# Windowed attention and HGRN recurrence layer with gated, normalised merge

A Trainium2 kernel in raw Bass, and a series of changes to it. Each change is traced through the code, then its result is given.

The kernel takes the tokens in three groups of 704 columns, and ACT, DVE and PE each walk the step list that `steps(g)` builds, acting on the kinds that concern them. Weights pass through eight SBUF slots, `w_unit`; in group 0 ACT makes the high half of each unit and DVE the low half, except that GpSimd makes the low halves of the first six, and the units listed in `KEEP` are stored in the DRAM tensor `w_parts`, from which later groups reload them. The remaining 14 gate blocks are computed as 49 products named in `OPS`, whose operands are formed anew in each group from raw loads, with tensors such as `t_hi` and `t_lo` as the split activation side. PE multiplies in three passes into eight PSUM banks, whose uses `PLAN` numbers ahead of time. Counted semaphores such as `w_high`, `w_split`, `t_high`, `raw_in` and the bank pairs `full` and `read` order the engines.

## The inputs

The reference program's inputs, by name, type and shape:

~~~text
x_prompt: float32 [1, 2048, 1024]
x_sample: float32 [1, 64, 1024]
cache_attn_k: float32 [1, 1, 128, 2, 64]
cache_attn_v: float32 [1, 1, 128, 2, 64]
state_hgrn: float32 [1, 1, 4, 128, 128]
norm_gain: float32 [1, 1024]
w_in: float32 [1, 1024, 5376]
attn_sinks: float32 [1, 8]
hgrn_lb_logits: float32 [2, 512]
hgrn_norm_gain: float32 [1, 512]
w_branch_a: float32 [1, 512, 1024]
w_branch_b: float32 [1, 512, 1024]
w_out: float32 [1, 1024, 1024]
final_norm_gain: float32 [1024]
~~~

## The kernel

This version passes the check below. Parts that the changes do not touch are left out, as marked.

~~~python
from collections import deque
from contextlib import ExitStack
import concourse.mybir as mybir
F32 = mybir.dt.float32
F32R = mybir.dt.float32r
BF16 = mybir.dt.bfloat16
I32 = mybir.dt.int32
ACT = mybir.ActivationFunctionType
ALU = mybir.AluOpType
AX = mybir.AxisListType
P = 128
D_MODEL = 1024
SEQ, DEC_SEQ = 2048, 64
CHUNK = 64
EPS = 1e-6
NEG_INF = -1e30
WINDOW = 128
HEAD_DIM = 64
A_KV = 2
A_GROUP = 4
ATTN_SCALE = HEAD_DIM ** -0.5
ROPE_DIM = HEAD_DIM // 4
ROPE_THETA = 500000.0
PAST_LEN = 512
B_HEADS = 4
CHUNKS = (SEQ + DEC_SEQ) // CHUNK
GROUPS = 3
NCH = CHUNKS // GROUPS
T = NCH * CHUNK
SUBS = [(0, 5), (5, NCH)]
HALF = max(b - a for a, b in SUBS) * CHUNK
KT = D_MODEL // P
TILES = [(i * P, min(P, T - i * P)) for i in range((T + P - 1) // P)]
NT = len(TILES)
MERGES = D_MODEL // P
START = 16
HT = T // 2
FIRST_PAIRS = 1
GATES = [f"{n}{j}" for n in ("ma", "mb") for j in range(MERGES)]
PLAIN = (["ak", "av", "bf0"] + [f"aq{j}" for j in range(A_GROUP)]
         + [f"{n}{h}" for h in range(B_HEADS) for n in ("bf", "bq", "bi", "bg")][1:]
         + [f"ag{j}" for j in range(A_GROUP)] + GATES[:2 * FIRST_PAIRS])
MIXED = GATES[2 * FIRST_PAIRS:]
BLOCKS = (PLAIN + MIXED + [f"wab{j}" for j in range(MERGES)]
          + [f"wo{j}" for j in range(MERGES)])
NB, NP = len(BLOCKS), len(PLAIN)
BLOCK = {n: b for b, n in enumerate(BLOCKS)}
FIRST = 3
PAIRS = len(MIXED) // 2
OPS = []
for pair in range(PAIRS):
    OPS += [("a11", pair)] + [("s4", pair - 1)] * (pair > 0)
    OPS += [(n, pair) for n in ("a12", "s3", "a22", "s2", "s1")]
OPS.append(("s4", PAIRS - 1))
NO = len(OPS)
OP = {o: n for n, o in enumerate(OPS)}
OP_BANK = {"a11": 0, "a12": 0, "a22": 1, "s3": 2, "s2": 3, "s1": 4, "s4": 4}
AHEAD = 4
FINISH_AFTER = [OP[o] for o in (("a12", 0), ("s3", 0), ("s2", 0), ("a12", 1),
                                ("s4", 1), ("a12", 2), ("a12", 2), ("s3", 2))]
HALVES = 8
NAMES = ([(b, i) for b in range(NP) for i in range(2)] + [(o, 0) for o in OPS]
         + [(b, i) for b in range(NP + len(MIXED), NB) for i in range(2)])
UNITS = len(NAMES)
LOW_FROM = 2 * FIRST
PART = {n: u for u, n in enumerate(NAMES)}
def ring():
    order, held = deque(range(HALVES)), {}
    loads, place, older, nth, raw, below = [0] * HALVES, {}, {}, {}, [], []
    for g in range(GROUPS):
        for name in NAMES:
            if name == (OPS[0], 0):
                raw.append([order.popleft() for _ in range(3)])
                below.append([held[h] for h in raw[g]])
            if name == (BLOCK["wab0"], 0):
                order.extendleft(reversed(raw[g]))
                for i, h in enumerate(raw[g]):
                    held[h] = f"raw_{i + 1}"
            h = order.popleft()
            order.append(h)
            u = g, *name
            place[u], older[u], held[h] = h, held.get(h), u
            if g and not (name[0] in OP) or name[0] not in OP:
                loads[h] += 1
                nth[u] = loads[h]
    return place, older, nth, raw, below
PLACE, OLDER, NTH, RAW, BELOW_RAW = ring()
MADE = {(g, *name) for g in range(GROUPS) for name in NAMES if g == 0 or name[0] in OP}
KEEP = [name for name in NAMES if name[0] not in OP]
KEPT = {}
for n in KEEP:
    KEPT[0, *n] = 1 + sum(PLACE[u] == PLACE[0, *n] for u in KEPT)
def split_no(g, n):
    return n + 1 if g == 0 else UNITS + (g - 1) * NO + n - 2 * NP + 1
X_STEPS = {0: [("x_square", 0, 0)], 1: [("x_square", 1, 0)], 2: [("x_sum", 0, 0)],
           **{3 + q: [("x_split", 0, q)] for q in range(4)},
           7: [("x_sum", 1, 0)], **{8 + q: [("x_split", 1, q)] for q in range(4)}}
X_ALL = ([("x_square", 0, 0), ("x_sum", 0, 0), ("x_square", 1, 0)] + [("x_split", 0, q) for q in range(4)]
         + [("x_sum", 1, 0)] + [("x_split", 1, q) for q in range(4)])
OUT = ([(j, s) for j in range(KT // 2) for s in range(2)] + [(j, s) for s in range(2) for j in range(KT // 2, KT)])
SQUARES = len(OUT) - 2
def lows_after(step):
    kind, a, s = step
    if kind == "evac":
        b = BLOCK[a] + 2
        late = a in ("av", "bf0")
        names = [(b, i) for i in range(2) if (s == 1 if late else i == s)] if FIRST <= b < NP else []
        names += {("ma0", 1): [(OPS[0], 0), (OPS[1], 0)], ("ma1", 1): [(OPS[2], 0), (OPS[3], 0)]}.get((a, s), [])
    elif step == ("t_low", 3, 0):
        names = [(OPS[4], 0)]
    elif kind == "prod":
        names = [(OPS[a + 4], 0)] if 1 <= a < NO - 4 else []
        names += [(BLOCK["wab0"], i) for i in range(2) if a == NO - 2]
    elif kind == "refill":
        names = [(BLOCK["wab1"], i) for i in range(2)]
    elif (kind, s) in (("ya", 1), ("yb", 0)):
        names = [(BLOCK[f"wab{a}"] + 2, int(kind == "yb"))]
    elif kind == "out" and a < MERGES - 2:
        names = [(BLOCK[f"wo{a}"] + 2, i) for i in range(2) if (i == s if a < KT // 2 else s == 0)]
    else:
        names = []
    return [PART[n] for n in names if PART[n] >= LOW_FROM]
def steps(g):
    last, out = g == GROUPS - 1, []
    def block(n):
        return [(kind, n, s) for s in range(2) for kind in ("proj", "evac")]
    hgrn = [["kend_t0", "kend_t1"], ["v_t0", "v_t1"], ["scores_b0", "scores_b1"], ["update0"],
            [], ["read_out0", "read_out1"], [], ["sum_sq0", "sum_sq1"]]
    def recurrence(n, h):
        return [(k[:-1], h, int(k[-1])) for k in hgrn[n]] if h >= 0 else []
    out += [(kind, n, s) for s in range(2) for n in ("ak", "av", "bf0") for kind in ("proj", "evac")]
    if g:
        out[4:4] = [("y_sum", 1, g - 1)]
        out[7:7] = [("y_back", 1, g - 1)]
    for n in ["aq0", "aq1"]:
        out += block(n)
    out += [("v_win", r, 0) for r in range(3)] + [("k_win", 0, 0)]
    for n in ["aq2", "aq3"]:
        out += block(n)
    heads = [(f"{n}{h}", s) for h in range(B_HEADS) for n in ("bf", "bq", "bi", "bg") for s in range(2)]
    for n, half in list(enumerate(heads))[2:]:
        h, i, k = n // 8, n % 8, (n - 2) // 2
        out.append(("proj", *half))
        chunk = [("attend", k - 2, 0)] if n % 2 else [("probs_t", k - 2, 0), ("scores", k, 0)]
        parts = [[t for t in chunk if 0 <= t[1] < NCH], [("evac", *half)], recurrence(i, h - 1)]
        order = {0: (2, 0, 1), 3: (0, 1, 2)}.get(i, (0, 2, 1))
        out += [t for j in order for t in parts[j]]
        if n % 2 == 0:
            out += [(kind, c, 0) for kind, c in (("softmax", k), ("normalise", k - 1)) if 0 <= c < NCH]
        if i == 4:
            out.append(("keys", h, 0))
        if i == 0 and h >= 2:
            out.append(("finish", h - 2, 0))
        if h == B_HEADS - 1:
            out += {6: [("t_mix", 0, 0), ("t_mix", 1, 0)], 7: [("t_mix", 2, 0)]}.get(i, [])
    gates = [(f"ag{j}", s) for j in range(A_GROUP) for s in range(2)]
    for n, half in enumerate(gates):
        parts = [("evac", *half)], recurrence(n, B_HEADS - 1)
        out += [("proj", *half)] + (parts[1] + parts[0] if n == 1 else parts[0] + parts[1])
        if n == 4:
            out.append(("finish", B_HEADS - 2, 0))
        if n >= 5:
            out.append(("t_high", n - 5, 0))
    def prep(*ops):
        return [("prep", n, 0) for n in ops if n < NO]
    firsts = PLAIN[NP - 2 * FIRST_PAIRS:]
    for n, half in enumerate((m, s) for m in firsts for s in range(2)):
        out += [("proj", *half), ("evac", *half)]
        if n == 2 * len(firsts) - 4:
            out += prep(0, 1)
        out += {0: [("t_low", 0, 0)], 1: [("t_low", 1, 0), ("t_low", 2, 0)]}.get(n, [])
        if n == 2 * len(firsts) - 2:
            out += prep(2, 3)
    out += [("t_last", 0, 0), ("prod", 0, 0)] + prep(4) + [("t_low", 3, 0)]
    for n in range(1, NO):
        out += ([("prod", n, 0)] + prep(n + AHEAD))[::1 if OPS[n][0] == "a11" else -1]
        out += [("finish_part", B_HEADS - 1, k) for k, at in enumerate(FINISH_AFTER) if at == n]
        out += {NO - 3: [("fetch", 0, 0)], NO - 1: [("fetch", 1, 0), ("refill", 0, 0)]}.get(n, [])
    for j in range(MERGES):
        out += [(n, j, s) for n in ("ya", "yb") for s in range(2)]
    for n, (j, s) in enumerate(OUT):
        if not last:
            out += X_STEPS.get(n, [])
        out.append(("out", j, s))
        if (j, s) == (KT - 3, 1):
            out += [("y_sum", 0, g), ("y_back", 0, g)]
    if last:
        out += [("y_sum", 1, g), ("y_back", 1, g)]
    out = [t for step in out for t in [step] + [("low", u, 0) for u in lows_after(step) if (g, *NAMES[u]) in MADE]]
    return out
def banks(step):
    kind, a, b = step
    return {"v_win": [7 - a], "k_win": [4], "scores": [3, 4], "probs_t": [5], "attend": [6],
            "kend_t": [7 - b], "v_t": [7 - b], "scores_b": [7 - 2 * b], "update": [3, 4, 5, 6, 7],
            "read_out": [7 - b], "sum_sq": [7 - 2 * b], "x_sum": [6 + a],
            "y_sum": [3 + a]}.get(kind, [])
def plan(g, count):
    count, use, proj = list(count), {}, 2 * g
    place = {}
    for s in steps(g):
        if s[0] in ("proj", "ya", "yb", "out"):
            bs, proj = [proj % 3], proj + 1
        elif s[0] == "prod":
            bs = [OP_BANK[OPS[s[1]][0]]]
        else:
            bs = banks(s) if s[0] != "evac" else []
        place[s] = bs
        for b in bs:
            use[s, b] = count[b]
            count[b] += 1
    return use, place, count
PLAN = []
for group in range(GROUPS):
    PLAN.append(plan(group, PLAN[-1][2] if PLAN else [int(b in (6, 7)) for b in range(8)]))
UPDATE_BANKS = {5: [0, 2], 3: [4, 6], 4: [1, 3, 5, 7], 7: [8, 10], 6: [9]}
UPDATE_BANK = {c: b for b, cs in UPDATE_BANKS.items() for c in cs}
def program(nc, x_t, w, cache_k, cache_v, state, norm_gain, sinks, lb_logits, hgrn_gain, final_gain,
            rope_cos, rope_sin, causal, identity, first_mask, keep_state,
            y, win_k, win_v, state_first, state_last):
    ctx = ExitStack()
    base = (nc.sbuf_base + 31) // 32 * 32
    top = [base]
    def sb(name, shape, dt=F32, at=None):
        size = 2 if dt == BF16 else 4
        for n in shape[1:]:
            size *= n
        size = (size + 31) // 32 * 32
        if at is None:
            at = top[0]
            top[0] += size
        return nc.alloc_sbuf_tensor_at(name, shape, dt, offset=at), at, at + size
    def own(name, shape, dt=F32, at=None):
        return sb(name, shape, dt, at)[0]
    x_hi = own("x_hi", [P, KT, T], F32R)
    x_lo, at_x_lo, _ = sb("x_lo", [P, KT, T], F32R)
# ... lines 236 to 246 left out
    for h in range(HALVES):
        t, at, end = sb(f"w_unit{h}", [P, 2, KT // 2, P], F32R)
        w_unit.append(t)
        w_at.append(at)
        w_raw.append(own(f"w_raw{h}", [P, KT // 2, P], F32, (at + end) // 2))
    raws = [[own(f"raw_{i + 1}_{g}", [P, KT, P], F32, w_at[h]) for i, h in enumerate(RAW[g])] for g in range(len(RAW))]
    parts = nc.dram_tensor("w_parts", (UNITS, P, 2, KT // 2, P), F32).ap()
    ident, ones = own("ident", [P, P]), own("ones", [P, P])
# ... lines 255 to 273 left out
    f, at_f, _ = sb("f", [P, T + 1])
    prod = own("prod", [P, T])
    sq, at_sq, _ = sb("sq", [P, T])
    sq_lo = own("sq_lo", [P, T], F32R, at_sq)
# ... lines 278 to 312 left out
    pb = [nc.alloc_psum_tensor(f"bank{b}", [P, 512], F32) for b in range(8)]
    full = [nc.alloc_semaphore(f"bank{b}_full") for b in range(8)]
    read = [nc.alloc_semaphore(f"bank{b}_read") for b in range(8)]
# ... lines 316 to 329 left out
    s_made = sem("s_made")
    t_back, t_made, t_high, t_split, t_one_low = (sem("t_back"), sem("t_made"), sem("t_high"), sem("t_split"),
                                                  sem("t_one_low"))
    sq_high, sq_split = sem("sq_high"), sem("sq_split")
# ... lines 334 to 347 left out
    def use(g, last, step, b):
        if g is None:
            return 0
        return PLAN[g][0][step, b]
    def wait_full(eng, g, last, step, b):
        eng.wait_ge(full[b], use(g, last, step, b) + 1)
    def wait_read(eng, g, last, step, b):
        eng.wait_ge(read[b], START + use(g, last, step, b) + 1)
    def wait_block_read(eng, g, last, name):
        halves = [("proj", name, s) for s in range(2)]
        if bank_of(g, halves[0]) != bank_of(g, halves[1]):
            wait_read(eng, g, last, halves[0], bank_of(g, halves[0]))
        wait_read(eng, g, last, halves[1], bank_of(g, halves[1]))
    def wait_bank_free(eng, g, last, step, b):
        eng.wait_ge(read[b], START + use(g, last, step, b))
    def bank_of(g, step):
        return PLAN[g][1][step][0]
    def sub(s):
        return SUBS[s][0] * CHUNK, SUBS[s][1] * CHUNK
    def wait_used(eng, u):
        g, name, i = u
        last = g == GROUPS - 1
        if name in OP:
            step = ("prod", OP[name], 0)
        elif BLOCKS[name].startswith("wo"):
            step = ("out", int(BLOCKS[name][2:]), 1)
        elif BLOCKS[name].startswith("wab"):
            step = ("ya" if i == 0 else "yb", int(BLOCKS[name][3:]), 1)
        else:
            step = ("proj", BLOCKS[name], 1)
        wait_full(eng, g, last, step, bank_of(g, step))
    def wait_kept(eng, u):
        if u in KEPT:
            eng.wait_ge(w_kept[PLACE[u]], 16 * KEPT[u])
    def wait_op_done(eng, g, last, n):
        step = ("prod", n, 0)
        wait_full(eng, g, last, step, bank_of(g, step))
    def wait_ring(eng, g, n):
        u = OLDER[g, OPS[n], 0]
        wait_used(eng, u)
        wait_kept(eng, u)
    def high_of(u):
        return w_unit[PLACE[u]][:, 0]
    def low_of(u):
        return w_unit[PLACE[u]][:, 1]
    def op_source(g, n):
        raw_1, raw_2, raw_3 = raws[g]
        return {"a11": raw_1[:, 0:4, :], "a12": raw_1[:, 4:8, :], "a22": raw_2[:, 4:8, :], "s1": raw_3[:, 0:4, :],
                "s4": raw_3[:, 4:8, :]}.get(OPS[n][0], w_raw[PLACE[g, OPS[n], 0]][:])
    def wait_op_split(eng, g, op, p):
        eng.wait_ge(w_split, split_no(g, PART[(op, p), 0]))
    def groups(eng, body):
        for g in range(GROUPS):
            body(g, g == GROUPS - 1)
    def first_square(s, q):
        n = sub(s)[1] - sub(s)[0]
        tile, i = [[(x_sq, 0), (x_sq, 1), (x_acc, 1), (x_acc, 0)], [(x_sq, 0), (x_sq, 1), (x_acc, 1), (x_sq, 0)]][s][q]
        return tile[:, i, :, 0:n]
    def add_squares(eng, s, gn):
        n = sub(s)[1] - sub(s)[0]
        v = x_acc[:, s, :, 0:n]
        for q in range(1, 4):
            eng.wait_ge(x_squared[s], 4 * gn + q + 1)
            eng.tensor_tensor(v, v, x_sq[:, (3 * s + q - 1) % 2, :, 0:n], ALU.add).then_inc(x_added[s], 1)
            eng.wait_ge(x_added[s], 3 * gn + q)
        eng.tensor_tensor(v[:, 0], v[:, 0], v[:, 1], ALU.add).then_inc(x_summed[s], 1)
    block = ctx.enter_context(nc.Block())
    @block.sync
    def _(sp):
        def free(v):
            wait_used(sp, v)
            wait_kept(sp, v)
        def load_unit(g, name, i):
            u = g, name, i
            v, h = OLDER[u], PLACE[u]
            if v in ("raw_1", "raw_2"):
                at = g
                sp.wait_ge(s_made, 4 * PAIRS * (at + 1))
                wait_op_split(sp, at, "a22", PAIRS - 1)
            elif v == "raw_3":
                wait_op_split(sp, g, "s4", PAIRS - 1)
            elif v:
                free(v)
            if g:
                sp.dma_start(w_unit[h][:].bitcast(F32), parts[PART[name, i]]).then_inc(w_landed[h], 16)
            else:
                sp.dma_start(w_raw[h][:], w[name, :, 4 * i:4 * i + 4, :]).then_inc(w_landed[h], 16)
        def load_block(g, b):
            for i in range(2):
                load_unit(g, b, i)
        def load_pair(g, p):
            b = NP + 2 * p
            raw_1, raw_2, _ = raws[g]
            if p == 0:
                for u in BELOW_RAW[g]:
                    free(u)
            else:
                sp.wait_ge(s_made, 4 * (PAIRS * g + p))
                wait_op_split(sp, g, "a22", p - 1)
            sp.dma_start(raw_1[:, 0:4, :], w[b, :, 0:4, :]).then_inc(raw_in[0], 16)
            sp.dma_start(raw_1[:, 4:8, :], w[b, :, 4:8, :]).then_inc(raw_in[1], 16)
            sp.dma_start(raw_2[:, 0:4, :], w[b + 1, :, 0:4, :]).then_inc(raw_in[2], 16)
            sp.dma_start(raw_2[:, 4:8, :], w[b + 1, :, 4:8, :]).then_inc(raw_in[3], 16)
        def load_tables(g):
            sp.dma_start(cos[:], rope_cos[g]).then_inc(rope_in, 16)
            sp.dma_start(sin[:], rope_sin[g]).then_inc(rope_in, 16)
        def fetch_x(g, s):
            lo, hi = sub(s)
            for q in range(4):
                k = slice(2 * q, 2 * q + 2)
                sp.dma_start(x_raw[:, k, lo:hi], x_t[g, :, k, lo:hi]).then_inc(x_landed[s][q], 16)
        def store_y(g, s):
            lo, hi = sub(s)
            for q in range(4):
                k = slice(2 * q, 2 * q + 2)
                sp.wait_ge(y_made, 8 * g + 4 * s + q + 1)
                sp.dma_start(y[g, :, k, lo:hi], res[:, k, lo:hi]).then_inc(y_out, 16)
        fetch_x(0, 0)
        sp.dma_start(gain[:], norm_gain).then_inc(gain_in, 16)
        load_block(0, 0)
        fetch_x(0, 1)
        load_block(0, 1)
        load_block(0, 2)
        for t, a in ((carry_k, cache_k), (carry_v, cache_v), (ident, identity), (caus, causal),
                     (gain_b, hgrn_gain), (sink, sinks), (carry_s, state), (fgain, final_gain)):
            sp.dma_start(t[:], a).then_inc(consts_in, 16)
        load_block(0, 3)
        load_tables(0)
        def body(g, last):
            sp.wait_ge(row_max, START + NCH * g)
            sp.dma_start(amask[:], first_mask[g]).then_inc(flags_in, 16)
            sp.wait_ge(last_made, START + B_HEADS * g)
            sp.dma_start(keep[:], keep_state[g]).then_inc(flags_in, 16)
            for b in range(HALVES // 2, NP):
                load_block(g, b)
                if g and b == HALVES // 2 + 1:
                    store_y(g - 1, 1)
            for p in range(PAIRS):
                load_pair(g, p)
            for j in range(MERGES):
                load_block(g, BLOCK[f"wab{j}"])
                if j == 3 and not last:
                    fetch_x(g + 1, 0)
                    fetch_x(g + 1, 1)
                    load_tables(g + 1)
            for i in range(KT):
                load_block(g, BLOCK[f"wo{i}"])
                if i == 3:
                    s = ("yb", MERGES - 1, 1)
                    wait_full(sp, g, last, s, bank_of(g, s))
                    for q in range(4):
                        k = slice(2 * q, 2 * q + 2)
                        sp.dma_start(res[:, k, :], x_t[g, :, k, :]).then_inc(res_in[q], 16)
            if not last:
                for b in range(HALVES // 2 - 1):
                    load_block(g + 1, b)
            store_y(g, 0)
            if not last:
                load_block(g + 1, HALVES // 2 - 1)
            else:
                store_y(g, 1)
        groups(sp, body)
        sp.wait_ge(y_out, START + 16 * 8 * GROUPS)
        sp.wait_ge(windows_out, 16 * 4 * GROUPS)
        sp.wait_ge(first_out, START + 16 * B_HEADS * GROUPS)
        sp.wait_ge(last_out, START + 16 * B_HEADS * GROUPS)
    @block.gpsimd
    def _(pool):
        for signal in (*read, raw_free, f_used, finished, merged, gated_a, first_out, last_out, y_out,
                       row_max, last_made, q_roped):
            pool.sem_inc(signal, START)
        def low(name, i):
            u = 0, name, i
            pool.wait_ge(w_high, PART[name, i] + 1)
            pool.tensor_tensor(low_of(u), w_raw[PLACE[u]][:], high_of(u).bitcast(F32),
                               ALU.subtract).then_inc(w_split, 1)
        def x_back(dst, k, t):
            v = slice(4 * k, 4 * k + 4), slice(HT * t, HT * t + HT)
            pool.tensor_tensor(dst, x_hi[:, v[0], v[1]].bitcast(F32), x_lo[:, v[0], v[1]].bitcast(F32),
                               ALU.add).then_inc(t_back, 1)
        def body(g, last):
            for name in NAMES:
                if name == (BLOCK["ag0"], 1):
                    wait_read(pool, g, last, ("attend", NCH - 1, 0), 6)
                    pool.wait_ge(windows_out, 16 * 4 * (g + 1))
                    pool.wait_ge(f_used, START + B_HEADS * (g + 1))
                    x_back(t_sum[:, 2], 1, 1)
                    x_back(t_top[:, 0], 0, 1)
                if name == (BLOCK["wo3"], 1) and not last:
                    add_squares(pool, 1, g + 1)
        for i in range(2):
            low(0, i)
        pool.sem_inc(x_added[1], 3)
        pool.sem_inc(x_summed[1], 1)
        for b in range(1, FIRST):
            for i in range(2):
                low(b, i)
        groups(pool, body)
    @block.scalar
    def _(act):
        kept = [0]
        def keep_to(part):
            while kept[0] < len(KEEP) and PART[KEEP[kept[0]]] <= part:
                n = PART[KEEP[kept[0]]]
                h = PLACE[0, *NAMES[n]]
                act.wait_ge(w_split, n + 1)
                act.dma_start(parts[n], w_unit[h][:].bitcast(F32)).then_inc(w_kept[h], 16)
                kept[0] += 1
        def high(b):
            for i in range(2):
                u = 0, b, i
                act.wait_ge(w_landed[PLACE[u]], 16 * NTH[u])
                act.activation(high_of(u), w_raw[PLACE[u]][:], ACT.Copy).then_inc(w_high, 1)
        def op_high(g, n):
            op, p = OPS[n]
            wait_ring(act, g, n)
            if op in ("a11", "a12", "a22"):
                act.wait_ge(raw_in[{"a11": 0, "a12": 1, "a22": 3}[op]], 16 * (PAIRS * g + p + 1))
            else:
                act.wait_ge(s_made, 4 * (PAIRS * g + p) + (1 if op == "s3" else 4))
            act.activation(high_of((g, OPS[n], 0)), op_source(g, n), ACT.Copy).then_inc(w_high, 1)
            if g == 0:
                keep_to(PART[OPS[n], 0] - 2)
        def prepare_x(step, g, gn, last):
            kind, s, _ = step
            lo, hi = sub(s)
            n = hi - lo
            def times_gain(q):
                act.wait_ge(x_squared[s], 4 * gn + q + 1)
                for kt in (2 * q, 2 * q + 1):
                    v = x_raw[:, kt, lo:hi]
                    ins = act.activation(v, v, ACT.Copy, scale=gain[:, kt:kt + 1])
                ins.then_inc(x_gained, 1)
# ... lines 581 to 624 left out
        def body(g, last):
            def ahead(n):
                b = BLOCK[n] + 2
                if g == 0 and FIRST <= b < NB and (b < NP or BLOCK[n] >= NP):
                    high(b)
                    keep_to(PART[b, 0] - 2)
                elif g == 0 and b >= NB:
                    keep_to(PART[BLOCK[n] + 1, 1] if BLOCK[n] + 1 < NB else UNITS - 1)
            for step in steps(g):
# ... lines 634 to 694 left out
                elif kind == "k_win":
# ... lines 696 to 699 left out
                    wait_read(act, g, last, ("v_win", 2, 0), 5)
                    for i, c in enumerate((0, NCH - 1)):
                        act.dma_start(win_k[g, i], k_win[:, i, :]).then_inc(windows_out, 16)
                        act.dma_start(win_v[g, i], v_win[:, c, :]).then_inc(windows_out, 16)
# ... lines 704 to 753 left out
                elif kind == "sum_sq":
# ... lines 755 to 757 left out
                    act.activation(rs[:, lo:hi], pb[b][:, 0:hi - lo], ACT.Sqrt, scale=1.0 / P,
                                   bias=eps[:]).then_inc(read[b], 1)
                elif kind == "t_high":
                    act.wait_ge(t_made, 4 * g + (4 if a else 2))
                    act.activation(t_hi[:, a], t_sum[:, a], ACT.Copy).then_inc(t_high, 1)
                elif kind == "t_last":
                    done = ("proj", PLAIN[-1], 1)
                    wait_full(act, g, last, done, bank_of(g, done))
                    act.activation(x_hi[:, 0:4, HT:T], t_one[:], ACT.Copy).then_inc(t_high, 1)
                elif kind == "prep":
                    op_high(g, a)
                elif kind == "fetch":
                    if g == 0:
                        high(BLOCK[f"wab{a}"])
                        keep_to(PART[BLOCK[f"wab{a}"], 0] - 2)
                elif kind == "prod":
                    op, p = OPS[a]
                    bank = bank_of(g, step)
                    q = p + FIRST_PAIRS
                    br, j = q // 4, 2 * (q % 4)
                    if op == "a11":
                        wait_full(act, g, last, step, bank)
                        if q == 4:
                            act.wait_ge(finished, START + B_HEADS * (g + 1))
                        act.activation(u_sum[:, p % 2, :], pb[bank][:, 0:HT], ACT.Copy).then_inc(read[bank], 1)
                    elif op == "a12":
                        wait_full(act, g, last, step, bank)
                        act.activation(sig[:, br, j, 0:HT], pb[bank][:, 0:HT], ACT.Sigmoid).then_inc(read[bank], 1)
                    elif op in ("s2", "s1", "s4"):
                        mixed = ("prod", OP["a22", p], 0) if op == "s2" else step
                        wait_read(act, g, last, mixed, bank_of(g, mixed))
                        v = sig[:, br, j, HT:T] if op == "s4" else sig[:, br, j + 1, (HT if op == "s1" else 0):][:, 0:HT]
                        act.activation(v, v, ACT.Sigmoid).then_inc(gates_made, 1)
                elif kind == "ya" and s == 0:
# ... lines 792 to 815 left out
    def _(dve):
        links = [0]
        def link(ins):
            links[0] += 1
            ins.then_inc(dve_step, 1)
            dve.wait_ge(dve_step, links[0])
# ... lines 822 to 836 left out
                def x_low(q):
                    k = slice(2 * q, 2 * q + 2)
                    dve.wait_ge(x_high, 8 * gn + 4 * s + q + 1)
                    dve.tensor_tensor(x_lo[:, k, lo:hi], x_raw[:, k, lo:hi], x_hi[:, k, lo:hi].bitcast(F32),
                                      ALU.subtract).then_inc(x_split, 1)
# ... lines 842 to 877 left out
        link(dve.tensor_scalar(neg_sink[:], sink[:], -1.0, None, ALU.mult))
        def low(g, n):
            name, i = NAMES[n]
            u = g, name, i
            if (g, n) == (0, LOW_FROM):
                dve.wait_ge(w_split, LOW_FROM)
            dve.wait_ge(w_high, split_no(g, n))
            source = op_source(g, OP[name]) if name in OP else w_raw[PLACE[u]][:]
            dve.tensor_tensor(low_of(u), source, high_of(u).bitcast(F32), ALU.subtract).then_inc(w_split, 1)
        def split(hi, lo, val):
            link(dve.tensor_copy(hi, val))
            return dve.tensor_tensor(lo, val, hi.bitcast(F32), ALU.subtract)
        def add_out_squares(g, n):
            lo, hi = sub(OUT[n][1])
            dve.wait_ge(y_squared, len(OUT) * g + n + 1)
            dve.wait_ge(y_added, SQUARES * g + n - 2)
            dve.tensor_tensor(y_acc[:, lo:hi], y_acc[:, lo:hi], y_sq[:, n % 2, 0:hi - lo],
                              ALU.add).then_inc(y_added, 1)
        def rotate(dst, first):
            v = "p (c t) -> p c t"
            link(dve.tensor_tensor(dst, raw[:].rearrange(v, t=CHUNK), cos[:].rearrange(v, t=CHUNK), ALU.mult))
            link(dve.stream_shuffle(swap[:], raw[:], [i ^ (ROPE_DIM // 2) for i in range(32)]))
            dve.tensor_tensor(swap[:], swap[:], sin[:], ALU.mult).then_inc(raw_free, 1)
            dve.wait_ge(raw_free, START + first)
            return dve.tensor_tensor(dst, dst, swap[:].rearrange(v, t=CHUNK), ALU.add)
        def body(g, last):
            dve.sem_clear(dve_step)
            links[0] = 0
            for step in steps(g):
                kind, a, s = step
                if kind == "evac":
# ... lines 909 to 930 left out
                    elif n == "bf" and s == 1:
# ... lines 932 to 937 left out
                        link(dve.memset(f[:, 0:T + 1:CHUNK], 0.0))
                        link(dve.tensor_tensor_scan(prod[:], f[:, 0:T], start_f[:], 0.0, ALU.mult, ALU.add))
                        link(dve.tensor_copy(decay[:, h, :], prod[:, CHUNK - 1:T:CHUNK]))
                    elif n == "bq":
                        h = int(a[2:])
                        wait_full(dve, g, last, step, bank)
                        dve.tensor_tensor(q_dec[:, h, lo:hi], src, prod[:, lo:hi], ALU.mult).then_inc(read[bank], 1)
                    elif n == "bg":
                        h = int(a[2:])
# ... lines 947 to 961 left out
                elif kind == "keys":
# ... lines 963 to 966 left out
                    dve.tensor_tensor_scan(rev[:, ::-1], f[:, T:0:-1], end_one[:, ::-1],
                                           0.0, ALU.mult, ALU.add).then_inc(f_used, 1)
                    link(dve.reciprocal(inv[:], prod[:]))
                    dve.wait_ge(f_used, START + B_HEADS * g + h + 1)
                    link(dve.tensor_tensor(inv[:], inv[:], keyb[:], ALU.mult))
# ... lines 972 to 1080 left out
                    def back(dst, k, t):
                        v = slice(4 * k, 4 * k + 4), slice(HT * t, HT * t + HT)
                        return dve.tensor_tensor(dst, x_hi[:, v[0], v[1]].bitcast(F32),
                                                 x_lo[:, v[0], v[1]].bitcast(F32), ALU.add)
# ... lines 1085 to 1096 left out
                elif kind == "t_low" and a == 3:
                    dve.wait_ge(t_high, 4 * g + 4)
                    dve.tensor_tensor(x_lo[:, 0:4, HT:T], t_one[:], x_hi[:, 0:4, HT:T].bitcast(F32),
                                      ALU.subtract).then_inc(t_one_low, 1)
                elif kind == "t_low":
                    dve.wait_ge(t_high, 4 * g + a + 1)
                    dve.tensor_tensor(t_lo[:, a], t_sum[:, a], t_hi[:, a].bitcast(F32),
                                      ALU.subtract).then_inc(t_split, 1)
                elif kind == "prep" and OPS[a][0] == "s3":
                    n, at = a, PAIRS * g + OPS[a][1]
                    raw_1, raw_2, _ = raws[g]
                    wait_ring(dve, g, n)
                    dve.wait_ge(raw_in[0], 16 * (at + 1))
                    dve.wait_ge(raw_in[2], 16 * (at + 1))
                    dve.tensor_tensor(w_raw[PLACE[g, OPS[n], 0]][:], raw_1[:, 0:4, :], raw_2[:, 0:4, :],
                                      ALU.subtract).then_inc(s_made, 1)
                elif kind == "prep" and OPS[a][0] == "s2":
                    n, at = a, PAIRS * g + OPS[a][1]
                    raw_1, raw_2, raw_3 = raws[g]
                    s_two = w_raw[PLACE[g, OPS[n], 0]][:]
                    dve.wait_ge(raw_in[3], 16 * (at + 1))
                    dve.tensor_tensor(raw_3[:, 0:4, :], raw_2[:, 0:4, :], raw_2[:, 4:8, :], ALU.add).then_inc(s_made, 1)
                    wait_ring(dve, g, n)
                    dve.wait_ge(s_made, 4 * at + 2)
                    dve.tensor_tensor(s_two, raw_3[:, 0:4, :], raw_1[:, 0:4, :], ALU.subtract).then_inc(s_made, 1)
                    dve.wait_ge(raw_in[1], 16 * (at + 1))
                    dve.wait_ge(s_made, 4 * at + 3)
                    dve.tensor_tensor(raw_3[:, 4:8, :], raw_1[:, 4:8, :], s_two, ALU.subtract).then_inc(s_made, 1)
                elif kind == "prod" and OPS[a][0] in ("s2", "s1", "s4"):
# ... lines 1126 to 1129 left out
                    def take(dst, add, of):
                        at = ("prod", OP[of, p], 0)
                        b = bank_of(g, at)
                        wait_full(dve, g, last, at, b)
                        dve.tensor_tensor(dst, add, pb[b][:, 0:HT], ALU.add).then_inc(read[b], 1)
                        if of in ("s2", "s3"):
                            wait_read(dve, g, last, at, b)
                    if op == "s2":
                        wait_read(dve, g, last, ("prod", OP["a11", p], 0), 0)
                        take(u, u, "s2")
                        take(v_sum[:], u, "s3")
# ... lines 1141 to 1147 left out
                elif kind == "refill" and not last:
                    wait_op_done(dve, g, last, NO - 1)
                    dve.memset(start_f[:], 0.0)
                    link(dve.memset(end_one[:], 0.0))
                    link(dve.memset(end_one[:, CHUNK - 1:T:CHUNK], 1.0))
                elif kind == "ya":
# ... lines 1154 to 1157 left out
                    if a % 2 == 0 and s == 0:
                        n = sum(o[0] in ("s2", "s1", "s4") for o in OPS[:OP["s4", 4 + a // 2 - FIRST_PAIRS] + 1])
                        dve.wait_ge(gates_made, 3 * PAIRS * g + n)
                    dve.tensor_tensor(v, v, pb[bank][:, 0:hi - lo], ALU.mult).then_inc(read[bank], 1)
                elif kind == "yb":
# ... lines 1163 to 1197 left out
    def _(pe):
        def three_pass(out, w_h, w_l, m_h, m_l, first, last_of_bank, **more):
            pe.matmul(out, w_h, m_h, start=first, stop=False, **more)
            pe.matmul(out, w_h, m_l, start=False, stop=False, **more)
            return pe.matmul(out, w_l, m_h, start=False, stop=last_of_bank, **more)
        def x_side(op, k):
            old = {"a11": (0, 0), "a12": (4, 0), "s1": (0, HT), "s4": (4, HT)}
            if op in old:
                k0, t0 = old[op]
                return [t[:, k0 + k, t0:t0 + HT] for t in (x_hi, x_lo)]
            q = {"s3": 0, "a22": 1, "s2": 2}[op]
            return [t[:, q, k, :] for t in (t_hi, t_lo)]
        def wait_unit(u):
            if u in MADE:
                pe.wait_ge(w_split, split_no(u[0], PART[u[1:]]))
            else:
                pe.wait_ge(w_landed[PLACE[u]], 16 * NTH[u])
# ... lines 1215 to 1237 left out
        def body(g, last):
            for step in steps(g):
# ... lines 1240 to 1257 left out
                elif kind == "prod":
# ... lines 1259 to 1262 left out
                    if p == 0 and op in ("s3", "a22", "s2"):
                        pe.wait_ge(t_split, 3 * g + {"s3": 1, "a22": 2, "s2": 3}[op])
                    if p == 0 and op == "s1":
                        pe.wait_ge(t_one_low, g + 1)
# ... lines 1267 to 1411 left out
def rope_tables():
    import numpy as np
    half = ROPE_DIM // 2
    inv = np.power(np.float32(ROPE_THETA), -np.arange(half, dtype=np.float32) * np.float32(2.0 / ROPE_DIM))
    pos = np.concatenate([PAST_LEN + np.arange(DEC_SEQ), np.arange(SEQ)]).astype(np.float32)
    ang = (inv.astype(np.float32)[:, None] * pos[None, :]).astype(np.float32).astype(np.float64)
    cos = np.ones((HEAD_DIM, pos.size), np.float32)
    sin = np.zeros((HEAD_DIM, pos.size), np.float32)
    cos[:half], cos[half:ROPE_DIM] = np.cos(ang), np.cos(ang)
    sin[:half], sin[half:ROPE_DIM] = -np.sin(ang), np.sin(ang)
    return [np.ascontiguousarray(np.tile(t, (A_KV, 1)).reshape(P, GROUPS, T).transpose(1, 0, 2))
            for t in (cos, sin)]
# ... lines 1424 to 1426 left out
    def heads(rows):
        return rows.reshape(A_KV, A_GROUP, HEAD_DIM, -1).transpose(1, 0, 2, 3).reshape(A_GROUP, P, -1)
    def tiled(cols):
        return cols.reshape(KT, P, P).transpose(1, 0, 2)
# ... lines 1431 to 1475 left out
OUTPUTS = {
# ... lines 1477 to 1479 left out
def kernel(**inputs):
# ... lines 1481 to 1485 left out
    args = {n: nc.dram_tensor(f"in_{n}", a.shape, mybir.dt.from_np(a.dtype), kind="ExternalInput").ap()
            for n, a in arrays.items()}
    outs = {n: nc.dram_tensor(f"out_{n}", shape, F32, kind="ExternalOutput").ap() for n, shape in OUTPUTS.items()}
# ... lines 1489 to 1499 left out
~~~

## The check

Each version is built for the chip and then run in the instruction-level simulator with its race detector on. The run must end, and the outputs must be finite and agree with the reference within bounds. A version can fail by a data race (a PSUM bank conflict among them), a semaphore race, a deadlock, NaN or inf, wrong values, a read of memory that it has not written, or a refusal by the build. The simulator fills memory that was never written with NaN and refuses most reads of bytes that still belong to an earlier tile.

## Change 1, to the kernel above

~~~diff
--- before.py
+++ after.py
@@ -482,8 +482,12 @@
                 load_block(g, b)
                 if g and b == HALVES // 2 + 1:
                     store_y(g - 1, 1)
-            for p in range(PAIRS):
-                load_pair(g, p)
+            if g == 0:
+                for p in range(PAIRS):
+                    load_pair(g, p)
+            else:
+                for o in OPS:
+                    load_unit(g, o, 0)
             for j in range(MERGES):
                 load_block(g, BLOCK[f"wab{j}"])
                 if j == 3 and not last:
~~~

From the second group on, the change has the sync engine load the gate operands one unit at a time from `w_parts` through `load_unit`, in place of the `load_pair` loads. Two things are to be checked: whether every `parts` row read for an entry of `OPS` has been written before, and whether `raw_in` reaches the counts that `op_high` and the `prep` steps await in later groups.

For `g` of 1 or 2, `load_unit` issues `sp.dma_start(w_unit[h][:].bitcast(F32), parts[PART[name, i]])`. The 49 entries of `OPS` follow the 56 units of `PLAIN` in `NAMES`, so the new loop reads rows 56 to 104. The stores are made by `keep_to`, which walks `KEEP = [name for name in NAMES if name[0] not in OP]`; that list holds rows 0 to 55 and 105 to 136 only. The first new load, for `OPS[0]` in group 1, takes over the slot of the second unit of `ag3`. It waits in `free(v)` for `("proj", "ag3", 1)` of group 1 and then copies row 56 of `w_parts`, which holds nothing but NaN.

Each `raw_in` semaphore stands at 7 × 16 = 112 after the seven `load_pair` calls of group 0. In group 1 `op_high` awaits 16 × (7 + 0 + 1) = 128 for the first `a11`, so ACT would stall there as a second fault. That `prep` comes after the `ag3` projections, and a stalled ACT does not hold back the sync queue, so the unwritten row is read first.

Verdict: it produces NaN or inf.

Result: the version produced NaN or inf.

~~~text
NonfiniteError: w_parts has 131072 nan elements, 100%
~~~

## Change 2, to the kernel above

This one passes the check and is taken as given; a later change starts from it.

~~~diff
--- before.py
+++ after.py
@@ -56,7 +56,7 @@
 OP = {o: n for n, o in enumerate(OPS)}
 OP_BANK = {"a11": 0, "a12": 0, "a22": 1, "s3": 2, "s2": 3, "s1": 4, "s4": 4}
 AHEAD = 4
-FINISH_AFTER = [OP[o] for o in (("a12", 0), ("s3", 0), ("s2", 0), ("a12", 1),
+FINISH_AFTER = [OP[o] for o in (("s3", 0), ("a12", 0), ("a12", 0), ("a12", 1),
                                 ("s4", 1), ("a12", 2), ("a12", 2), ("s3", 2))]
 HALVES = 8
 NAMES = ([(b, i) for b in range(NP) for i in range(2)] + [(o, 0) for o in OPS]
@@ -109,8 +109,10 @@
     elif step == ("t_low", 3, 0):
         names = [(OPS[4], 0)]
     elif kind == "prod":
-        names = [(OPS[a + 4], 0)] if 1 <= a < NO - 4 else []
+        names = [(OPS[a + 4], 0)] if 1 <= a < NO - 4 and OPS[a][0] != "s1" else []
         names += [(BLOCK["wab0"], i) for i in range(2) if a == NO - 2]
+    elif kind == "prep" and OPS[a - 4][0] == "s1" and a >= 4:
+        names = [(OPS[a], 0)]
     elif kind == "refill":
         names = [(BLOCK["wab1"], i) for i in range(2)]
     elif (kind, s) in (("ya", 1), ("yb", 0)):
@@ -173,7 +175,7 @@
             out += prep(2, 3)
     out += [("t_last", 0, 0), ("prod", 0, 0)] + prep(4) + [("t_low", 3, 0)]
     for n in range(1, NO):
-        out += ([("prod", n, 0)] + prep(n + AHEAD))[::1 if OPS[n][0] == "a11" else -1]
+        out += ([("prod", n, 0)] + prep(n + AHEAD))[::1 if OPS[n][0] in ("a11", "s1") else -1]
         out += [("finish_part", B_HEADS - 1, k) for k, at in enumerate(FINISH_AFTER) if at == n]
         out += {NO - 3: [("fetch", 0, 0)], NO - 1: [("fetch", 1, 0), ("refill", 0, 0)]}.get(n, [])
     for j in range(MERGES):
~~~

## Change 3, on top of change 2

This one passes the check and is taken as given; some later changes start from it.

~~~diff
--- before.py
+++ after.py
@@ -50,13 +50,13 @@
 OPS = []
 for pair in range(PAIRS):
     OPS += [("a11", pair)] + [("s4", pair - 1)] * (pair > 0)
-    OPS += [(n, pair) for n in ("a12", "s3", "a22", "s2", "s1")]
+    OPS += [(n, pair) for n in (("a12", "s3") if pair else ("s3", "a12")) + ("a22", "s2", "s1")]
 OPS.append(("s4", PAIRS - 1))
 NO = len(OPS)
 OP = {o: n for n, o in enumerate(OPS)}
 OP_BANK = {"a11": 0, "a12": 0, "a22": 1, "s3": 2, "s2": 3, "s1": 4, "s4": 4}
 AHEAD = 4
-FINISH_AFTER = [OP[o] for o in (("s3", 0), ("a12", 0), ("a12", 0), ("a12", 1),
+FINISH_AFTER = [OP[o] for o in (("a12", 0), ("s3", 0), ("s2", 0), ("a12", 1),
                                 ("s4", 1), ("a12", 2), ("a12", 2), ("s3", 2))]
 HALVES = 8
 NAMES = ([(b, i) for b in range(NP) for i in range(2)] + [(o, 0) for o in OPS]
~~~

## Change 4, on top of change 3

~~~diff
--- before.py
+++ after.py
@@ -50,7 +50,7 @@
 OPS = []
 for pair in range(PAIRS):
     OPS += [("a11", pair)] + [("s4", pair - 1)] * (pair > 0)
-    OPS += [(n, pair) for n in (("a12", "s3") if pair else ("s3", "a12")) + ("a22", "s2", "s1")]
+    OPS += [(n, pair) for n in ("a12", "s3", "a22", "s2", "s1")]
 OPS.append(("s4", PAIRS - 1))
 NO = len(OPS)
 OP = {o: n for n, o in enumerate(OPS)}
~~~

The change gives every pair in `OPS` the same order, with `a12` before `s3`, and leaves the rest of the schedule's code as it was. Two things are to be checked: whether the positions that `FINISH_AFTER` looks up in `OP` keep the `finish_part` pieces in a valid order, and whether `w_high` and `w_split` still count units in the order of `NAMES`.

`OPS` now begins `a11`, `a12`, `s3`, `a22`, `s2`, `s1` at positions 0 to 5, and pair p ≥ 1 starts at 6 + 7(p − 1). `FINISH_AFTER` evaluates to 1, 2, 4, 8, 14, 15, 15, 16. Pieces 0 to 7 therefore come in index order, with 5 ahead of 6 after product 15, at the same products as in the kernel at the top; none of these is an `s1`. All precede product 20, the `a11` where ACT awaits `finished`.

The `prep` steps run from 0 to 48 in ascending order, and `op_high` adds one to `w_high` each time. The `low` steps give the `OPS` units 0 to 3 after the `ma0` and `ma1` evacuations and unit 4 after `("t_low", 3, 0)`; product a then brings unit a + 4. Behind an `s1`, unit a + 4 is the next `s3` (5 to 9, up to 40 to 44), and its `low` follows its `prep`. DVE has thus raised `s_made` for ACT before it awaits `w_high`. Both semaphores rise in the order of `NAMES`: 137 counts in group 0 and 49 in each later group, as `split_no` assumes.

Verdict: it passes the check.

Result: the version passed the check.

## Change 5, on top of change 3

~~~diff
--- before.py
+++ after.py
@@ -161,10 +161,9 @@
         out += [("proj", *half)] + (parts[1] + parts[0] if n == 1 else parts[0] + parts[1])
         if n == 4:
             out.append(("finish", B_HEADS - 2, 0))
-        if n >= 5:
-            out.append(("t_high", n - 5, 0))
+    out.append(("t_mix", 0, 0))
     def prep(*ops):
-        return [("prep", n, 0) for n in ops if n < NO]
+        return [("prep", n, 0) for n in ops if g == 0 and n < NO]
     firsts = PLAIN[NP - 2 * FIRST_PAIRS:]
     for n, half in enumerate((m, s) for m in firsts for s in range(2)):
         out += [("proj", *half), ("evac", *half)]
~~~

The change removes the `t_high` steps from the schedule, appends one more `t_mix` step for index 0, and emits `prep` steps in the first group only. Two things are to be checked: whether `t_high` still reaches the counts that the `t_low` steps await, and whether `w_high` reaches `split_no` for the `low` steps of `OPS` in later groups.

The `t_high` step holds `act.activation(t_hi[:, a], t_sum[:, a], ACT.Copy).then_inc(t_high, 1)`, and the schedule no longer emits it. The `t_last` step also raises `t_high`, but what it writes is `x_hi[:, 0:4, HT:T]`. In group 0 `t_low` 0 waits with `dve.wait_ge(t_high, 4 * g + a + 1)` for 1. ACT's `t_last` waits for the full bank of `("proj", PLAIN[-1], 1)` and takes the semaphore from 0 to 1. This one count releases `t_low` 0, and DVE subtracts `t_hi[:, a].bitcast(F32)` although the copy that fills it was never issued. The read finds bytes that were not written as `t_hi`; a chip would subtract whatever lay there.

Taken by itself, the confined `prep` would leave `w_high` at 137 after group 0, one for each unit. The first `low` of `OPS` in group 1 awaits `split_no(1, 56)`, which is 137 + 0 + 56 − 56 + 1 = 138, and `op_high` belongs to the `prep` steps that are now confined to group 0. DVE would stop there, but `t_low` 0 of group 0 stands earlier on DVE, so the bad read comes first.

Verdict: it reads memory that it has not written, or goes out of bounds.

Result: the version read memory that it had not written, or went out of bounds.

~~~text
RuntimeError: Attempt to read data for sbuf tensor t_hi_148 (id: 105) accessed memory that's potentially conflicting with
  - t_top_150 (line 232, 
~~~

## Change 6, to the kernel above

~~~diff
--- before.py
+++ after.py
@@ -168,13 +168,12 @@
         out += [("proj", *half), ("evac", *half)]
         if n == 2 * len(firsts) - 4:
             out += prep(0, 1)
-        out += {0: [("t_low", 0, 0)], 1: [("t_low", 1, 0), ("t_low", 2, 0)]}.get(n, [])
+        out += {1: [("t_high", 0, 0)], 2: [("t_high", 1, 0), ("t_high", 2, 0), ("t_low", 0, 0)]}.get(n, [])
         if n == 2 * len(firsts) - 2:
-            out += prep(2, 3)
-    out += [("t_last", 0, 0), ("prod", 0, 0)] + prep(4) + [("t_low", 3, 0)]
+            out += prep(2, 3) + [("t_low", 1, 0), ("t_low", 2, 0)]
+    out += [("t_last", 0, 0), ("prod", 0, 0)] + prep(4) + [("t_low", 3, 0), ("finish", B_HEADS - 1, 0)]
     for n in range(1, NO):
         out += ([("prod", n, 0)] + prep(n + AHEAD))[::1 if OPS[n][0] == "a11" else -1]
-        out += [("finish_part", B_HEADS - 1, k) for k, at in enumerate(FINISH_AFTER) if at == n]
         out += {NO - 3: [("fetch", 0, 0)], NO - 1: [("fetch", 1, 0), ("refill", 0, 0)]}.get(n, [])
     for j in range(MERGES):
         out += [(n, j, s) for n in ("ya", "yb") for s in range(2)]
~~~

The change emits `t_high` steps 0 to 2 and moves `t_low` steps 0 to 2 later among the first gate blocks, and replaces the spread `finish_part` steps by one `finish` step. Two things are to be checked: whether each `t_low` and product still finds `t_hi` and `t_lo` ready without a cyclic wait, and whether that `finish` completes the last head's work and raises `finished` as its waiters require.

The loop over `gates` still appends `("t_high", n - 5, 0)` for n of 5, 6 and 7, and the new entries emit `t_high` 0, 1 and 2 again among the blocks of `firsts`. ACT thus raises `t_high` seven times in a group: three, three more, and one in `t_last`. In group 0 `t_low` 0 awaits 1, which the first copy into `t_hi[:, 0]` supplies. The second `t_high` 0 writes `t_hi[:, 0]` once more and takes the count from 3 to 4. DVE's wait for 1 does not cover that write, nor do the `w_high` waits of the `low` steps before it, since ACT makes those units earlier, so its read of `t_hi[:, 0]` and ACT's second write are unordered, which is a data race.

Further counts slip as well: `t_low` 3 awaits 4, which the second `t_high` 0 gives before `t_last` has written `x_hi`, and group 1 starts at 7 where its `t_low` 0 awaits only 5. A chip can read stale data at `t_low` 3.

The `finish` step for head 3 stands before product 1, and the printed waiter on `finished` is product 20. It also follows `t_low` 0, so the race is met ahead of it.

Verdict: it fails with a data race.

Result: the version failed with a data race.

~~~text
RaceCondition: Single-core race (core 0)
READ(t_hi_148) without proper synchronization with prior op WRITE(t_hi_148) which is Activation instruction #330, but this READ is only synchronized with Activation instructions through #327.
Prior Instruction I-1746 : ACT Activation wait:S[t_made]>=2 out=[dt.float32r@t_hi_148_set:[[4224, 128], [1, 1408]]] in=[dt.float32@t_sum_151_set:[[4224, 128], [1, 1408]], 0, 1, 0] func=ActivationFunctionType.Copy  update:S[t_high]++1
Current Instruction I-4499 : DVE TensorTensor wait:S[t_high]>=1 out=[dt.float32r@t_lo_149_set:[[4224, 128], [1, 1408]]] in=[dt.float32@t_sum_151_set:[[4224, 128], [1, 1408]], dt.float32@t_hi_148_set:[[4224, 128], [1, 1408]]] op=AluOpType.subtract  update:S[t_split]++1
~~~
